# A change to a kernel

A Trainium2 kernel in Tile for eight cores. Each change is traced through the code before it is run; then its result is given, and at the end why.

## The inputs

From the reference program:

~~~python
D_MODEL = 1024
BATCH = 1
SEQ = 1024
DEPTH = 1
CHUNK = 64
SGU_BLOCK = 128
SGU_WIDTH = D_MODEL
SGU_GROUPS = 8
SGU_GROUP_DIM = SGU_WIDTH // SGU_GROUPS
RWKV_HEAD = 64
RWKV_WIDTH = D_MODEL
RWKV_HEADS = RWKV_WIDTH // RWKV_HEAD
DECAY_LORA = max(32, int(round(1.8 * D_MODEL ** 0.5 / 32)) * 32)
ICLR_LORA = max(32, int(round(1.8 * D_MODEL ** 0.5 / 32)) * 32)
GATE_LORA = max(32, int(round(0.6 * D_MODEL ** 0.8 / 32)) * 32)
D_FF = int(round(8 * D_MODEL / 3 / 128)) * 128
CONV_WIDTH = 3
LN_EPS = 1e-5
GN_EPS = 64e-5
ALPHA = (2.0 * DEPTH) ** 0.25
BETA = (8.0 * DEPTH) ** -0.25
SHIFT_W = 3 * RWKV_WIDTH + DECAY_LORA + ICLR_LORA + GATE_LORA
IN_COLS = 2 * SGU_WIDTH + SHIFT_W + 2 * D_MODEL
IN_SPLITS = [SGU_WIDTH, 2 * SGU_WIDTH, 2 * SGU_WIDTH + SHIFT_W]
RWKV_SPLITS = [RWKV_WIDTH, 2 * RWKV_WIDTH, 3 * RWKV_WIDTH, 3 * RWKV_WIDTH + DECAY_LORA,
               3 * RWKV_WIDTH + DECAY_LORA + ICLR_LORA]
_first_inputs = setup_float32
~~~

The reference program's inputs, by name, type and shape, before any split over the cores:

~~~text
x: bfloat16 [1, 1024, 1024]
ln_in_g: bfloat16 [1024]
ln_in_b: bfloat16 [1024]
w_in: bfloat16 [1, 1024, 7456]
b_gate: bfloat16 [1, 2048]
mu_shift: bfloat16 [1, 3360]
sgu_ln_g: bfloat16 [1, 1024]
sgu_ln_b: bfloat16 [1, 1024]
w_s: bfloat16 [1, 8, 128, 128]
b_s: bfloat16 [1, 8, 128]
w0: bfloat16 [1, 1024]
w2: bfloat16 [1, 64, 1024]
a0: bfloat16 [1, 1024]
a2: bfloat16 [1, 64, 1024]
g2: bfloat16 [1, 160, 1024]
k_k: bfloat16 [1, 1024]
k_a: bfloat16 [1, 1024]
r_k: bfloat16 [1, 16, 64]
lnx_g: bfloat16 [1, 1024]
lnx_b: bfloat16 [1, 1024]
w_o: bfloat16 [1, 1024, 1024]
ln1_g: bfloat16 [1, 1024]
ln1_b: bfloat16 [1, 1024]
w_up: bfloat16 [1, 1024, 5376]
conv_w: bfloat16 [1, 3, 2688]
conv_b: bfloat16 [1, 2688]
w_down: bfloat16 [1, 2688, 1024]
ln2_g: bfloat16 [1, 1024]
ln2_b: bfloat16 [1, 1024]
~~~

## The kernel

This version passes the check below. Parts that the changes do not touch are left out, as marked.

~~~python
import numpy as np
import ml_dtypes
from concourse import mybir
import concourse.bass as bass
F32 = mybir.dt.float32
BF = mybir.dt.bfloat16
AF = mybir.ActivationFunctionType
ALU = mybir.AluOpType
ALPHA = 2.0 ** 0.25
LN_EPS = 1e-5
GN_EPS = 64e-5
CDEC = 0.6065306597126334
ALL8 = ("core_a", "core_b", "hbm")
NF = 21
DFF = 2688
def input_shard_spec():
    s = {k: (None, ALL8) for k in ("sgu_ln_g", "sgu_ln_b", "w0", "a0", "k_k", "k_a", "lnx_g", "lnx_b")}
    s.update({k: (None, None, ALL8) for k in ("w2", "a2", "g2")})
    s["w_s"] = (None, ALL8, None, None)
    s["b_s"] = (None, ALL8, None)
    s["r_k"] = (None, ALL8, None)
    return s
# ... lines 23 to 38 left out
def kernel(tc, ins, outs):
    nc = tc.nc
    out = outs[0]
    V, A, G, P, S = nc.vector, nc.scalar, nc.gpsimd, nc.tensor, nc.sync
    groups = [list(range(8))]
    pid_s = S.partition_id()
    def load(o, i):
        return S.dma_start(out=o, in_=i if isinstance(i, bass.AP) else i[tuple(slice(None) for _ in i.shape)])
    import contextlib
    es = contextlib.ExitStack()
    with es:
        cst = es.enter_context(tc.sbuf_pool(name="cst", bufs=1))
        pj = es.enter_context(tc.psum_pool(name="pj", bufs=3))
        pr = es.enter_context(tc.psum_pool(name="pr", bufs=3))
        pz = es.enter_context(tc.psum_pool(name="pz", bufs=2))
        late = es.enter_context(tc.sbuf_pool(name="late", bufs=1))
        ph1 = contextlib.ExitStack()
        wts = ph1.enter_context(tc.sbuf_pool(name="wts", bufs=1))
        per = ph1.enter_context(tc.sbuf_pool(name="per", bufs=1))
        tmp = ph1.enter_context(tc.sbuf_pool(name="tmp", bufs=2))
        def PJ(dt=F32, shape=(128, 512)):
            return pj.tile(list(shape), dt, name="pjt", tag="pj")
        def PR(dt=F32, shape=(128, 512)):
            return pr.tile(list(shape), dt, name="prt", tag="pr")
        def PZ(shape=(128, 64)):
            return pz.tile(list(shape), F32, name="pzt", tag="pz")
        x2 = ins["x"][0]
        xall = [tmp.tile([128, 1024], BF, name="xb", tag="big", bufs=12) for _ in range(8)]
        pA = cst.tile([128, 128], BF, name="pA")
        pB = cst.tile([128, 128], BF, name="pB")
        pC = cst.tile([128, 128], BF, name="pC")
        pD = cst.tile([128, 128], BF, name="pD")
        for t in (pA, pD, pC, pB):
            V.memset(t[:], 0.0)
        ident = cst.tile([128, 128], BF, name="ident")
        G.memset(ident[:], 0.0)
        G.affine_select(out=ident[:], in_=ident[:], pattern=[[1, 128]], compare_op=ALU.not_equal, fill=1.0, base=0, channel_multiplier=-1)
        nhalf = cst.tile([128, 16], F32, name="nhalf")
        G.memset(nhalf[:], -0.5)
        ones1 = cst.tile([128, 128], BF, name="ones1")
        G.memset(ones1[:], 1.0)
        wi = ins["w_in"][0].rearrange("(k p) c -> p k c", p=128)
        wp = {}
        def load_w(nm, base):
            t = wts.tile([128, 8, 128], BF, name="w_" + nm)
            load(t[:], wi[:, :, bass.ds(pid_s * 128 + base, 128)])
            wp[nm] = t
        def xload(b):
            load(xall[b][:], x2[b * 128:(b + 1) * 128, :])
# ... lines 88 to 101 left out
        wlora = wts.tile([128, 8, 288], BF, name="wlora")
        LOFF = 2048 + 3072
# ... lines 104 to 106 left out
        tab = cst.tile([128, 1024], BF, name="tab")
        load(tab[:], nc.inline_tensor(_tables(), name="tabs"))
        w2p = cst.tile([128, 128], BF, name="w2p")
        a2p = cst.tile([128, 128], BF, name="a2p")
        w0r = cst.tile([1, 128], BF, name="w0r")
# ... lines 112 to 120 left out
        g2a = cst.tile([128, 128], BF, name="g2a")
        g2b = cst.tile([32, 128], BF, name="g2b")
# ... lines 123 to 131 left out
        wsr = cst.tile([128, 128], BF, name="wsr")
        load(wsr[:], ins["w_s"][0, 0])
        sgb = cst.tile([128, 128], BF, name="sgb")
        load(sgb[:], ins["sgu_ln_b"][:, :].broadcast_to([128, 128]))
        bsr = cst.tile([1, 128], BF, name="bsr")
# ... lines 137 to 139 left out
        xo = per.tile([128, 1024], BF, name="xo")
        load(xo[:], x2[bass.ds(pid_s * 128, 128), :])
        lnb0 = per.tile([128, 2, 1024], BF, name="lnb0")
        def load_bc(dst, nm):
            src = ins[nm].rearrange("(o c) -> o c", o=1) if len(ins[nm].shape) == 1 else ins[nm][:, :]
            load(dst, src.broadcast_to([128, 1024]))
        load_bc(lnb0[:, 0, :], "ln_in_g")
        load_bc(lnb0[:, 1, :], "ln_in_b")
        wo = late.tile([128, 8, 1024], BF, name="wo")
# ... lines 149 to 152 left out
        FCH = 3
        def load_up(pool, c, hv):
            t = pool.tile([128, 8, FCH * 128], BF, name="wup%d_%d" % (c, hv))
            o = hv * DFF + c * FCH * 128
            for q in range(2):
                load(t[:, q * 4:(q + 1) * 4, :], wur[:, q * 4:(q + 1) * 4, o:o + FCH * 128])
            for j in range(FCH):
                wupt[(hv, c * FCH + j)] = (t, j)
# ... lines 161 to 168 left out
        bone = tab[:, 448:576]
        cmat = tab[:, 576:640]
        moff = tab[:, 640:1024].rearrange("p (l t) -> p l t", l=6)
        pcol = cst.tile([128, 64], F32, name="pcol")
        pcd = cst.tile([128, 16], F32, name="pcd")
        pcb = cst.tile([128, 84], F32, name="pcb")
        dv = cst.tile([128, 16], F32, name="dv")
        C = lambda i: pcol[:, i:i + 1]
        D = lambda i: dv[:, i:i + 1]
        def cols(dst, src, lo, hi):
            ps = PR(BF, (128, 128))
            P.transpose(ps[:], src[:], ident[:])
            V.tensor_copy(dst[:, lo:hi], ps[:, lo:hi])
        def cols_A():
            cols(pcol, pA, 0, 9)
            V.tensor_scalar(dv[:, 0:6], pcol[:, 0:6], -1.0, 1.0, op0=ALU.mult, op1=ALU.add)
            V.tensor_scalar(dv[:, 6:7], C(6), 0.5, None, op0=ALU.mult)
            V.tensor_scalar(dv[:, 7:8], C(8), 0.5, None, op0=ALU.mult)
            V.tensor_scalar(dv[:, 8:9], C(8), -0.5, 1.0, op0=ALU.mult, op1=ALU.add)
        def cols_C():
            cols(pcol, pC, 9, 49)
            V.tensor_scalar(dv[:, 9:11], pcol[:, 12:14], 0.5, None, op0=ALU.mult)
            V.tensor_scalar(dv[:, 11:12], C(14), 0.5, None, op0=ALU.mult)
            cols(pcb, pB, 0, 84)
        xTp = per.tile([128, 8, 1032], BF, name="xTp")
        xT = xTp[:, :, 8:1032]
        V.memset(xTp[:, :, 7:8], 0.0)
        def ln_stats(src, pool, pfx):
            st = pool.tile([128, 2, 6], F32, name=pfx + "st")
            for q in range(2):
                V.bn_stats(st[:, q, :], src[:, q * 512:(q + 1) * 512])
            mv_ = pool.tile([128, 2], F32, name=pfx + "mv")
            V.bn_aggr(mv_[:], st[:].rearrange("p a b -> p (a b)"))
            rs = pool.tile([128, 1], F32, name=pfx + "rs")
            V.tensor_scalar(rs[:], mv_[:, 1:2], LN_EPS, None, op0=ALU.add)
            G.tensor_tensor(rs[:], rs[:], nhalf[:, 0:1], op=ALU.pow)
            return mv_, rs
        def ln_stats_act(src, pool, pfx):
            jk = tmp.tile([128, 1024], BF, name="jk", tag="big", bufs=12)
            mv_ = pool.tile([128, 2], F32, name=pfx + "mv")
            A.activation(jk[:], src, AF.Identity, scale=1.0 / 1024, accum_out=mv_[:, 0:1])
            ng = pool.tile([128, 1], F32, name=pfx + "ng")
            A.activation(ng[:], mv_[:, 0:1], AF.Copy, scale=-1.0)
            A.activation(jk[:], src, AF.Square, bias=ng[:], accum_out=mv_[:, 1:2])
            rs = pool.tile([128, 1], F32, name=pfx + "rs")
            V.tensor_scalar(rs[:], mv_[:, 1:2], 1.0 / 1024, LN_EPS, op0=ALU.mult, op1=ALU.add)
            G.tensor_tensor(rs[:], rs[:], nhalf[:, 0:1], op=ALU.pow)
            return mv_, rs
        ON_ACT = (1, 3, 5)
# ... lines 218 to 233 left out
        T5 = 512
        def proj(w, hf, m=128):
            ps = PJ()
            for k in range(8):
                P.matmul(ps[0:m, :], lhsT=w(k), rhs=xT[:, k, hf * T5:(hf + 1) * T5], start=k == 0, stop=k == 7)
            return ps
        last = {}
        def shift_mix(nm, w, i, hf, m=128):
            ps = proj(w, hf, m)
            o = tmp.tile([128, T5], BF, name="mx_" + nm)
            A.activation(o[0:m, :], ps[0:m, :], AF.Identity, scale=dv[0:m, i:i + 1])
            V.scalar_tensor_tensor(o[0:m, 1:T5], ps[0:m, 0:T5 - 1], pcol[0:m, i:i + 1], o[0:m, 1:T5], op0=ALU.mult, op1=ALU.add)
            if hf == 0:
                lt = per.tile([128, 1], F32, name="lt_" + nm)
                V.tensor_scalar(lt[0:m, :], ps[0:m, T5 - 1:T5], pcol[0:m, i:i + 1], None, op0=ALU.mult)
                last[nm] = lt
            else:
                V.tensor_tensor(o[0:m, 0:1], o[0:m, 0:1], last[nm][0:m, :], op=ALU.add)
            return o
        def c3(t):
            return t.rearrange("p (n t) -> p n t", t=64)
        def blk2(ps, n, lhs, rhs, start=True, stop=True):
            for h in range(2):
                sl = slice(64 * h, 64 * h + 64)
                P.matmul(ps(sl), lhsT=lhs(sl), rhs=rhs(sl), start=start, stop=stop, tile_position=(64 * h, 64 * h))
        Zt = per.tile([128, 17, 64], BF, name="Zt")
        V.memset(Zt[:, 0, :], 0.0)
        sgv = per.tile([128, 8, 128], BF, name="sgv")
        stv = per.tile([128, 8, 6], F32, name="stv")
        mixT = per.tile([128, 1024], BF, name="mixT")
        lo = per.tile([128, 3, 128], BF, name="lo")
        V.memset(lo[:, 2, :], 0.0)
        lg = per.tile([128, 8, 384], BF, name="lg")
        pid_p = P.partition_id()
        def lora_own():
            for j, (c0, m) in enumerate(((0, 128), (128, 128), (256, 32))):
                ps = PJ()
                for k in range(8):
                    P.matmul(ps[0:m, 0:129], lhsT=wlora[:, k, c0:c0 + m], rhs=xTp[:, k, bass.ds(pid_p * 128 + 7, 129)], start=k == 0, stop=k == 7)
                t = tmp.tile([128, 128], BF, name="lt")
                A.activation(t[0:m, :], ps[0:m, 1:129], AF.Identity, scale=dv[0:m, 3 + j:4 + j])
                V.scalar_tensor_tensor(t[0:m, :], ps[0:m, 0:128], pcol[0:m, 3 + j:4 + j], t[0:m, :], op0=ALU.mult, op1=ALU.add)
                if j == 0:
                    A.activation(lo[0:64, 0, :], t[0:64, :], AF.Tanh)
                    V.tensor_copy(lo[64:128, 0, :], t[64:128, :])
                else:
                    A.activation(t[0:m, :], t[0:m, :], AF.Tanh, scale=0.5)
                    V.tensor_scalar(lo[0:m, j, :], t[0:m, :], 0.25, 0.25, op0=ALU.mult, op1=ALU.add)
            with tc.collective(replica_groups=groups, shared_outs=[lg[:]], sems=1) as cc:
                (recv,) = cc.sems
                inc = cc.remote_dma_broadcast_einops(lg[:], lo[:].rearrange("p a b -> p (a b)"), remote_sem=recv, repeat="R p f -> S p R f")
                cc.wait_inc(recv, inc, acquire=[lg[:]])
        def bc_t(ap, n=8, w=64):
            return ap.unsqueeze(1).broadcast_to([128, n, w])
        def bc_n(ap, n=8, w=64):
            return ap.unsqueeze(2).broadcast_to([128, n, w])
        mixed = {}
        def rkv_proj(hf):
            for nm, i in (("k", 1), ("r", 0), ("v", 2)):
                mixed[nm, hf] = shift_mix(nm, lambda k: wp[nm][:, k, :], i, hf)
        def lgs(hf, j, m=128):
            return lg[0:m, hf * 4:(hf + 1) * 4, j * 128:(j + 1) * 128]
        def rwkv_half(hf):
            t0 = hf * T5
            kx, rx, vx = mixed["k", hf], mixed["r", hf], mixed["v", hf]
            psz = PR()
# ... lines 300 to 303 left out
            th = tmp.tile([128, T5], F32, name="th")
            A.activation(th[:], psz[:], AF.Tanh, scale=0.5)
            lw = tmp.tile([128, T5], BF, name="lw", tag="s", bufs=14)
            V.tensor_scalar(lw[:], th[:], 1.0, -0.5 * CDEC, op0=ALU.add, op1=ALU.mult)
            E1 = tmp.tile([128, T5], BF, name="E1")
            E0 = tmp.tile([128, T5], BF, name="E0", tag="s", bufs=14)
            E2 = tmp.tile([128, T5], BF, name="E2")
            PC = tmp.tile([128, 8], F32, name="PC")
# ... lines 312 to 323 left out
            psa = PR()
            P.matmul(psa[:], lhsT=a2p[:], rhs=lgs(hf, 0), start=True, stop=True)
            tha = tmp.tile([128, T5], BF, name="tha", tag="s", bufs=14)
            A.activation(tha[:], psa[:], AF.Tanh, scale=0.5, bias=D(6))
            kr = tmp.tile([128, T5], BF, name="kr", tag="s", bufs=14)
            V.tensor_scalar(kr[:], kx[:], C(7), None, op0=ALU.mult)
            sq = tmp.tile([128, T5], BF, name="sq", tag="s", bufs=14)
            A.activation(sq[:], kr[:], AF.Square)
            pss = PZ()
            for n in range(8):
                blk2(lambda s: pss[s, n:n + 1], n, lambda s: sq[s, n * 64:(n + 1) * 64], lambda s: ones1[s, 0:1])
            gam = tmp.tile([128, 8], F32, name="gam")
            V.tensor_scalar(gam[:], pss[:, 0:8], 1e-24, None, op0=ALU.max)
            V.reciprocal(gam[:], gam[:])
            gn = tmp.tile([128, 8], BF, name="gn")
            V.tensor_scalar(gn[:], gam[:], -1.0, None, op0=ALU.mult)
            mg = tmp.tile([128, 8, 2, 64], BF, name="mg", tag="big", bufs=12)
            for e in range(2):
                G.tensor_tensor(mg[:, :, e, :], bc_t(msk[:, e, :]), bc_n(gn[:]), op=ALU.mult)
            AR = tmp.tile([128, 8, 2, 64], BF, name="AR", tag="big", bufs=12)
            V.tensor_tensor(AR[:, :, 0, :], c3(kr[:]), c3(E0[:]), op=ALU.mult)
            ic = tmp.tile([128, T5], BF, name="ic", tag="s", bufs=14)
            V.tensor_scalar(ic[:], tha[:], 0.5, 0.5, op0=ALU.mult, op1=ALU.add)
            be = tmp.tile([128, T5], BF, name="be")
            V.tensor_tensor(be[:], kr[:], ic[:], op=ALU.mult)
            V.tensor_tensor(be[:], be[:], E2[:], op=ALU.mult)
            kf = tmp.tile([128, T5], BF, name="kf", tag="s", bufs=14)
            V.tensor_scalar(kf[:], tha[:], D(7), D(8), op0=ALU.mult, op1=ALU.add)
            kh = tmp.tile([128, T5], BF, name="kh")
            V.tensor_tensor(kh[:], kx[:], kf[:], op=ALU.mult)
            kt = tmp.tile([128, T5], BF, name="kt")
            V.tensor_tensor(kt[:], kh[:], E2[:], op=ALU.mult)
            V.tensor_tensor(AR[:, :, 1, :], c3(rx[:]), c3(E1[:]), op=ALU.mult)
            QA = tmp.tile([128, 8, 2, 64], BF, name="QA", tag="big", bufs=12)
            NA = tmp.tile([128, 8, 2, 64], BF, name="NA", tag="big", bufs=12)
# ... lines 359 to 369 left out
            def tok(src, rhs, nm):
                ps = PR()
                for n in range(8):
                    blk2(lambda s: ps[s, n * 64:(n + 1) * 64], n, lambda s: src(s, n), lambda s: rhs[s, :])
                return ps
            Rr = tmp.tile([128, 8, 128], BF, name="Rr", tag="big", bufs=12)
            ps = tok(lambda s, n: AR[s, n, 0, :], id64, "a")
            A.activation(Rr[:, :, 0:64], c3(ps[:]), AF.Copy)
            Bt = tmp.tile([128, 8, 64], BF, name="Bt")
            ps = tok(lambda s, n: be[s, n * 64:(n + 1) * 64], id64, "b")
            V.tensor_tensor(Bt[:], c3(ps[:]), bc_n(gn[:]), op=ALU.mult)
            Kt = tmp.tile([128, 8, 64], BF, name="Kt")
            ps = tok(lambda s, n: kt[s, n * 64:(n + 1) * 64], id64, "k")
            A.activation(Kt[:], c3(ps[:]), AF.Copy)
            Vt = tmp.tile([128, 8, 64], BF, name="Vt")
            ps = tok(lambda s, n: vx[s, n * 64:(n + 1) * 64], cmat, "v")
            A.activation(Vt[:], c3(ps[:]), AF.Copy)
            L = tmp.tile([128, 8, 64], BF, name="L")
            ps = tok(lambda s, n: QA[s, n, 0, :], id64, "l")
            A.activation(L[:], c3(ps[:]), AF.Copy)
            ps = PR()
# ... lines 391 to 393 left out
            Tt = tmp.tile([128, 8, 64], BF, name="Tt0", tag="s", bufs=14)
            V.tensor_tensor(Tt[:], QA[:, :, 0, :], bc_t(moff[:, 0, :]), op=ALU.mult)
            V.tensor_tensor(Tt[:], Tt[:], bc_t(id64), op=ALU.add)
            Tm = tmp.tile([128, 8, 64], BF, name="Tm0", tag="s", bufs=14)
            ps = tok(lambda s, n: Tt[s, n, :], id64, "t")
            A.activation(Tm[:], c3(ps[:]), AF.Copy)
            for l in range(1, 6):
                W = tmp.tile([128, 8, 64], BF, name="W%d" % (l % 2), tag="s", bufs=14)
                ps = PR()
                for n in range(8):
                    blk2(lambda s: ps[s, n * 64:(n + 1) * 64], n, lambda s: L[s, n, :], lambda s: Tt[s, n, :])
                V.tensor_tensor(W[:], c3(ps[:]), bc_t(moff[:, l, :]), op=ALU.mult)
                Tt2 = tmp.tile([128, 8, 64], BF, name="Tt%d" % (l % 2), tag="s", bufs=14)
                ps = PR()
                for n in range(8):
                    o_ = lambda s: ps[s, n * 64:(n + 1) * 64]
# ... lines 410 to 412 left out
                if l < 5:
                    Tm2 = tmp.tile([128, 8, 64], BF, name="Tm%d" % (l % 2), tag="s", bufs=14)
                    ps = PR()
                    for n in range(8):
                        o_ = lambda s: ps[s, n * 64:(n + 1) * 64]
# ... lines 418 to 420 left out
                    Tm = Tm2
                Tt = Tt2
            X = tmp.tile([128, 8, 128], BF, name="X", tag="big", bufs=12)
            for q in range(2):
# ... lines 425 to 429 left out
            MT = tmp.tile([128, 8, 64], BF, name="MT")
            ps = PR()
            for n in range(8):
                o_ = lambda s: ps[s, n * 64:(n + 1) * 64]
# ... lines 434 to 436 left out
            RA = tmp.tile([128, 8, 64], BF, name="RA")
            ps = PR()
            for n in range(8):
                blk2(lambda s: ps[s, n * 64:(n + 1) * 64], n, lambda s: X[s, n, 0:64], lambda s: QA[s, n, 1, :])
            V.tensor_tensor(RA[:], c3(ps[:]), AR[:, :, 1, :], op=ALU.add)
            for n in range(8):
                g = hf * 8 + n
                if g == 15:
                    break
                ps = PZ()
# ... lines 447 to 449 left out
                blk2(o_, n, lambda s: MT[s, n, :], lambda s: Zt[s, g, :], False, True)
                V.tensor_scalar(Zt[:, g + 1, :], ps[:, 0:64], PC[:, n:n + 1], None, op0=ALU.mult)
            psy = PR()
            for n in range(8):
                o_ = lambda s: psy[s, n * 64:(n + 1) * 64]
                blk2(o_, n, lambda s: X[s, n, 64:128], lambda s: QA[s, n, 1, :], True, False)
                blk2(o_, n, lambda s: Vt[s, n, :], lambda s: NA[s, n, 1, :], False, False)
                blk2(o_, n, lambda s: Zt[s, hf * 8 + n, :], lambda s: RA[s, n, :], False, True)
            y = tmp.tile([128, T5], BF, name="y", tag="s", bufs=14)
            A.activation(y[:], psy[:], AF.Copy)
            ysq = tmp.tile([128, T5], BF, name="ysq", tag="s", bufs=14)
            V.tensor_tensor(ysq[:], y[:], y[:], op=ALU.mult)
            psv = PZ()
            for n in range(8):
                blk2(lambda s: psv[s, n:n + 1], n, lambda s: ysq[s, n * 64:(n + 1) * 64], lambda s: ones1[s, 0:1])
            rsd = tmp.tile([128, 8], F32, name="rsd")
            V.tensor_scalar(rsd[:], psv[:, 0:8], 1.0 / 64, GN_EPS, op0=ALU.mult, op1=ALU.add)
            G.tensor_tensor(rsd[:], rsd[:], nhalf[:, 0:8], op=ALU.pow)
            Dg = tmp.tile([128, 8, 64], BF, name="Dg", tag="s", bufs=14)
# ... lines 469 to 472 left out
            V.tensor_scalar(y[:], y[:], C(10), C(11), op0=ALU.mult, op1=ALU.add)
            rkr = tmp.tile([128, T5], BF, name="rkr", tag="s", bufs=14)
            V.scalar_tensor_tensor(rkr[:], rx[:], C(9), kh[:], op0=ALU.mult, op1=ALU.mult)
            psb = PR()
            P.matmul(psb[:], lhsT=bone, rhs=rkr[:], start=True, stop=True)
            bn = tmp.tile([128, T5], BF, name="bn", tag="s", bufs=14)
            V.tensor_tensor(bn[:], vx[:], psb[:], op=ALU.mult)
            V.tensor_tensor(y[:], y[:], bn[:], op=ALU.add)
            psg = PR()
            P.matmul(psg[:], lhsT=g2a[:], rhs=lgs(hf, 1), start=True, stop=False)
            P.matmul(psg[:], lhsT=g2b[:], rhs=lgs(hf, 2, 32), start=False, stop=True)
            pgb = proj(lambda k: wp["gb"][:, k, :], hf)
            tgb = tmp.tile([128, T5], BF, name="tgb", tag="s", bufs=14)
            A.activation(tgb[:], pgb[:], AF.Tanh, scale=0.5, bias=D(10))
            gg = tmp.tile([128, T5], BF, name="gg", tag="s", bufs=14)
            V.scalar_tensor_tensor(gg[:], tgb[:], 1.0, psg[:], op0=ALU.add, op1=ALU.mult)
            V.tensor_tensor(mixT[:, t0:t0 + T5], y[:], gg[:], op=ALU.mult)
        def sgu_v(hf):
            for q in range(1):
                ps = PJ()
                for b in range(4):
                    blk = hf * 4 + b
                    for k in range(8):
                        P.matmul(ps[:, b * 128:(b + 1) * 128], lhsT=xT[:, k, blk * 128:(blk + 1) * 128], rhs=wp["sv"][:, k, :], start=k == 0, stop=k == 7)
                A.activation(sgv[:, hf * 4:(hf + 1) * 4, :].rearrange("p a b -> p (a b)"), ps[:], AF.Gelu)
                for b in range(4):
                    V.bn_stats(stv[:, hf * 4 + b, :], sgv[:, hf * 4 + b, :])
        def sgu_half(hf, rsv, mvv):
            t0 = hf * T5
            pu = proj(lambda k: wp["u"][:, k, :], hf)
            ug = tmp.tile([128, T5], BF, name="ug", tag="s", bufs=14)
            A.activation(ug[:], pu[:], AF.Gelu)
            pga = proj(lambda k: wp["ga"][:, k, :], hf)
            tga = tmp.tile([128, T5], BF, name="tga", tag="s", bufs=14)
            A.activation(tga[:], pga[:], AF.Tanh, scale=0.5, bias=D(9))
            psz = PJ()
            for b in range(4):
                blk = hf * 4 + b
                V.tensor_scalar(sgv[:, blk, :], sgv[:, blk, :], mvv[:, blk, 0:1], rsv[:, blk:blk + 1], op0=ALU.subtract, op1=ALU.mult)
                P.matmul(psz[:, b * 128:(b + 1) * 128], lhsT=sgv[:, blk, :], rhs=wsT[:], start=True, stop=True)
            zz = tmp.tile([128, T5], BF, name="zz")
            V.scalar_tensor_tensor(zz[:].rearrange("p (b t) -> p b t", b=4), psz[:].rearrange("p (b t) -> p b t", b=4), D(11),
                                   Cz[:].unsqueeze(1).broadcast_to([128, 4, 128]), op0=ALU.mult, op1=ALU.add)
            V.tensor_tensor(zz[:], zz[:], ug[:], op=ALU.mult)
            V.scalar_tensor_tensor(zz[:], tga[:], 1.0, zz[:], op0=ALU.add, op1=ALU.mult)
            return zz
        wsT = per.tile([128, 128], BF, name="wsT")
        Cz = per.tile([128, 128], F32, name="Cz")
        def sgu_consts():
            ps = PR(BF, (128, 128))
            P.transpose(ps[:], wsr[:], ident[:])
            V.tensor_copy(wsT[:], ps[:])
            V.memset(wsT[64:128, 0:64], 0.0)
            ps = PR(F32, (128, 128))
            P.matmul(ps[:], lhsT=sgb[:], rhs=wsT[:], start=True, stop=False)
            P.matmul(ps[:], lhsT=ones1[0:1, :], rhs=bsr[:], start=False, stop=True)
            V.tensor_scalar(Cz[:], ps[:], 0.5, None, op0=ALU.mult)
# ... lines 530 to 536 left out
        rwkv_half(0)
        sgu_v(0)
        sgu_v(1)
        sgu_consts()
        rst = per.tile([128, 8, 48], F32, name="rst")
        with tc.collective(replica_groups=groups, shared_outs=[rst[:]], sems=1) as cc:
            (recv,) = cc.sems
            inc = cc.remote_dma_broadcast_einops(rst[:], stv[:].rearrange("p a b -> p (a b)"), remote_sem=recv, repeat="R p f -> S p R f")
            cc.wait_inc(recv, inc, acquire=[rst[:]])
        mvv = per.tile([128, 8, 2], F32, name="mvv")
        for b in range(8):
            V.bn_aggr(mvv[:, b, :], rst[:, :, b * 6:(b + 1) * 6])
        rsv = per.tile([128, 8], F32, name="rsv")
        V.tensor_scalar(rsv[:], mvv[:, :, 1], LN_EPS, None, op0=ALU.add)
        G.tensor_tensor(rsv[:], rsv[:], nhalf[:, 0:8], op=ALU.pow)
        zzs = [sgu_half(hf, rsv, mvv) for hf in range(2)]
        rwkv_half(1)
        for hf in range(2):
            V.tensor_tensor(mixT[:, hf * T5:(hf + 1) * T5], mixT[:, hf * T5:(hf + 1) * T5], zzs[hf][:], op=ALU.add)
        xa = cst.tile([128, 1024], F32, name="xa")
        mvo, rso = ln_stats(xo[:], per, "lo")
        V.tensor_scalar(xa[:], xo[:], mvo[:, 0:1], rso[:], op0=ALU.subtract, op1=ALU.mult)
        G.tensor_tensor(xa[:], xa[:], lnb0[:, 0, :], op=ALU.mult)
        G.tensor_tensor(xa[:], xa[:], lnb0[:, 1, :], op=ALU.add)
        mk = cst.tile([128, 8, 128], BF, name="mk")
# ... lines 562 to 565 left out
        ph1.close()
        per = es.enter_context(tc.sbuf_pool(name="per2", bufs=1, reuse_waits="tile"))
        for c in range(4, 7):
            load_up(per, c, 1)
            load_up(per, c, 0)
        wdn = per.tile([128, NF, 1024], BF, name="wdn")
# ... lines 572 to 574 left out
        lnbc = per.tile([128, 4, 1024], BF, name="lnbc")
        for i, nm in enumerate(("ln1_g", "ln1_b", "ln2_g", "ln2_b")):
            load_bc(lnbc[:, i, :], nm)
        tmp = es.enter_context(tc.sbuf_pool(name="tmp2", bufs=3))
        h1 = per.tile([128, 1024], F32, name="h1", tag="hh")
# ... lines 580 to 585 left out
        x1n = per.tile([128, 1024], BF, name="x1n")
        V.tensor_scalar(x1n[:], h1[:], mv1[:, 0:1], rs1[:], op0=ALU.subtract, op1=ALU.mult)
        x1T = per.tile([128, 8, 130], BF, name="x1T")
# ... lines 589 to 599 left out
        hs = per.tile([128, 16], BF, name="hs")
        V.tensor_copy(hs[:].rearrange("p (k t) -> p k t", k=8), x1T[:, :, 128:130])
        hr = per.tile([128, 9, 16], BF, name="hr")
# ... lines 603 to 609 left out
        x1r = per.tile([128, 1024], F32, name="x1r")
        G.tensor_tensor(x1r[:], x1n[:], lnbc[:, 0, :], op=ALU.mult)
        G.tensor_tensor(x1r[:], x1r[:], lnbc[:, 1, :], op=ALU.add)
        vT = per.tile([128, NF, 128], BF, name="vT")
        hT = per.tile([128, NF, 128], BF, name="hT")
        W_ = lambda i, f: pcb[:, i * NF + f:i * NF + f + 1]
        def wsl(hv, f, k):
            t, j = wupt[(hv, f)]
            return t[:, k, j * 128:(j + 1) * 128]
        def val(f):
            ps = PR(F32, (128, 128))
            for k in range(8):
                P.matmul(ps[:], lhsT=wsl(1, f, k), rhs=x1T[:, k, 2:130], start=k == 0, stop=k == 7)
            A.activation(vT[:, f, :], ps[:], AF.Copy)
        def gate(f):
            ps = PJ(F32, (128, 130))
            for k in range(8):
                P.matmul(ps[:], lhsT=wsl(0, f, k), rhs=x1T[:, k, :], start=k == 0, stop=k == 7)
            t = tmp.tile([128, 128], F32, name="cv")
            A.activation(t[:], ps[:, 2:130], AF.Identity, scale=W_(2, f), bias=W_(3, f))
            V.scalar_tensor_tensor(t[:], ps[:, 1:129], W_(1, f), t[:], op0=ALU.mult, op1=ALU.add)
            V.scalar_tensor_tensor(t[:], ps[:, 0:128], W_(0, f), t[:], op0=ALU.mult, op1=ALU.add)
            ge = tmp.tile([128, 128], BF, name="ge")
            A.activation(ge[:], t[:], AF.Gelu)
            V.tensor_tensor(hT[:, f, :], ge[:], vT[:, f, :], op=ALU.mult)
        LEAD = 6
# ... lines 636 to 641 left out
        h2 = per.tile([128, 1024], F32, name="h2", tag="hh")
# ... lines 643 to 648 left out
        yo = per.tile([128, 1024], BF, name="yo")
# ... lines 650 to 652 left out
        yall = per.tile([128, 8, 1024], BF, name="yall")
# ... lines 654 to 659 left out
~~~

## The check

Each version is built for the chip and then run in the instruction-level simulator with its race detector on. The run must end, and the outputs must be finite and agree with the reference within bounds. A version can fail by a data race, a semaphore race, a deadlock, NaN or inf, wrong values, a read of memory that it has not written, or a refusal by the build. The simulator fills memory that was never written with NaN and refuses most reads of bytes that still belong to an earlier tile. Tile gives a tile its slot at its first write; tiles of one tag take their slots in the order in which the code first writes them, while other ready work may be reordered; a deadlock over slots is found when the kernel is built. The race detector takes semaphore waits and drains, with what follows from them, as order. Queue order serves between TensorE's matmuls and transposes, except in the row-tile case below; on another engine it does not order a compute instruction's write after an earlier compute instruction's read, whatever the distance. It also counts as data races, when nothing orders them, two engines on one PSUM bank and 32-partition quadrant, reads included; two matmuls from different row tiles of one tiling mode into one bank and quadrant; and two Pool instructions in which different Q7 cores both read or both write the same 16 partitions, the cores being counted from each operand's start partition. A wait on an engine's compute instruction covers its earlier compute instructions. Most reads of SBUF or PSUM bytes last written under another tensor's name are refused, padding included.

## Change 1, to the kernel above

~~~diff
--- before.py
+++ after.py
@@ -48,8 +48,8 @@
     es = contextlib.ExitStack()
     with es:
         cst = es.enter_context(tc.sbuf_pool(name="cst", bufs=1))
-        pj = es.enter_context(tc.psum_pool(name="pj", bufs=3))
-        pr = es.enter_context(tc.psum_pool(name="pr", bufs=3))
+        pj = es.enter_context(tc.psum_pool(name="pj", bufs=2))
+        pr = es.enter_context(tc.psum_pool(name="pr", bufs=4))
         pz = es.enter_context(tc.psum_pool(name="pz", bufs=2))
         late = es.enter_context(tc.sbuf_pool(name="late", bufs=1))
         ph1 = contextlib.ExitStack()
@@ -139,12 +139,9 @@
         load(pB[63:84, :], ins["conv_b"].rearrange("o (a b) -> (o a) b", b=128))
         xo = per.tile([128, 1024], BF, name="xo")
         load(xo[:], x2[bass.ds(pid_s * 128, 128), :])
-        lnb0 = per.tile([128, 2, 1024], BF, name="lnb0")
         def load_bc(dst, nm):
             src = ins[nm].rearrange("(o c) -> o c", o=1) if len(ins[nm].shape) == 1 else ins[nm][:, :]
             load(dst, src.broadcast_to([128, 1024]))
-        load_bc(lnb0[:, 0, :], "ln_in_g")
-        load_bc(lnb0[:, 1, :], "ln_in_b")
         wo = late.tile([128, 8, 1024], BF, name="wo")
         wur = ins["w_up"][0].rearrange("(k p) c -> p k c", p=128)
         wdr = ins["w_down"][0].rearrange("(f p) c -> p f c", p=128)
@@ -232,6 +229,7 @@
                 else:
                     V.tensor_scalar(dst, ps[:], pcd[:, k:k + 1], pcd[:, 8 + k:9 + k], op0=ALU.mult, op1=ALU.add)
         T5 = 512
+        NS = 14
         def proj(w, hf, m=128):
             ps = PJ()
             for k in range(8):
@@ -293,6 +291,50 @@
                 mixed[nm, hf] = shift_mix(nm, lambda k: wp[nm][:, k, :], i, hf)
         def lgs(hf, j, m=128):
             return lg[0:m, hf * 4:(hf + 1) * 4, j * 128:(j + 1) * 128]
+        add_, mul_, khs = {}, {}, {}
+        def fill(hf):
+            pgb = proj(lambda k: wp["gb"][:, k, :], hf)
+            tgb = tmp.tile([128, T5], BF, name="tgb", tag="s", bufs=NS)
+            A.activation(tgb[:], pgb[:], AF.Tanh, scale=0.5, bias=D(10))
+            yield
+            psg = PR()
+            P.matmul(psg[:], lhsT=g2a[:], rhs=lgs(hf, 1), start=True, stop=False)
+            P.matmul(psg[:], lhsT=g2b[:], rhs=lgs(hf, 2, 32), start=False, stop=True)
+            gg = tmp.tile([128, T5], BF, name="gg", tag="s", bufs=NS)
+            V.scalar_tensor_tensor(gg[:], tgb[:], 1.0, psg[:], op0=ALU.add, op1=ALU.mult)
+            mul_[hf] = tmp.tile([128, T5], BF, name="mul")
+            V.tensor_scalar(mul_[hf][:], gg[:], C(10), None, op0=ALU.mult)
+            yield
+            rkr = tmp.tile([128, T5], BF, name="rkr", tag="s", bufs=NS)
+            V.scalar_tensor_tensor(rkr[:], mixed["r", hf][:], C(9), khs[hf][:], op0=ALU.mult, op1=ALU.mult)
+            yield
+            psb = PR()
+            P.matmul(psb[:], lhsT=bone, rhs=rkr[:], start=True, stop=True)
+            bn = tmp.tile([128, T5], BF, name="bn")
+            V.tensor_tensor(bn[:], mixed["v", hf][:], psb[:], op=ALU.mult)
+            V.scalar_tensor_tensor(bn[:], bn[:], C(11), gg[:], op0=ALU.add, op1=ALU.mult)
+            yield
+            pu = proj(lambda k: wp["u"][:, k, :], hf)
+            ug = tmp.tile([128, T5], BF, name="ug", tag="s", bufs=NS)
+            A.activation(ug[:], pu[:], AF.Gelu)
+            yield
+            pga = proj(lambda k: wp["ga"][:, k, :], hf)
+            tga = tmp.tile([128, T5], BF, name="tga", tag="s", bufs=NS)
+            A.activation(tga[:], pga[:], AF.Tanh, scale=0.5, bias=D(9))
+            yield
+            V.scalar_tensor_tensor(ug[:], tga[:], 1.0, ug[:], op0=ALU.add, op1=ALU.mult)
+            psz = PJ()
+            for b in range(4):
+                blk = hf * 4 + b
+                V.tensor_scalar(sgv[:, blk, :], sgv[:, blk, :], mvv[:, blk, 0:1], rsv[:, blk:blk + 1], op0=ALU.subtract, op1=ALU.mult)
+                P.matmul(psz[:, b * 128:(b + 1) * 128], lhsT=sgv[:, blk, :], rhs=wsT[:], start=True, stop=True)
+            zz = tmp.tile([128, T5], BF, name="zz")
+            V.scalar_tensor_tensor(zz[:].rearrange("p (b t) -> p b t", b=4), psz[:].rearrange("p (b t) -> p b t", b=4), D(11),
+                                   Cz[:].unsqueeze(1).broadcast_to([128, 4, 128]), op0=ALU.mult, op1=ALU.add)
+            yield
+            V.tensor_tensor(zz[:], zz[:], ug[:], op=ALU.mult)
+            V.tensor_tensor(zz[:], zz[:], bn[:], op=ALU.add)
+            add_[hf] = zz
         def rwkv_half(hf):
             t0 = hf * T5
             kx, rx, vx = mixed["k", hf], mixed["r", hf], mixed["v", hf]
@@ -303,10 +345,10 @@
                 P.matmul(o_, lhsT=ones1[0:1, :], rhs=w0r[:], start=False, stop=True)
             th = tmp.tile([128, T5], F32, name="th")
             A.activation(th[:], psz[:], AF.Tanh, scale=0.5)
-            lw = tmp.tile([128, T5], BF, name="lw", tag="s", bufs=14)
+            lw = tmp.tile([128, T5], BF, name="lw", tag="s", bufs=NS)
             V.tensor_scalar(lw[:], th[:], 1.0, -0.5 * CDEC, op0=ALU.add, op1=ALU.mult)
             E1 = tmp.tile([128, T5], BF, name="E1")
-            E0 = tmp.tile([128, T5], BF, name="E0", tag="s", bufs=14)
+            E0 = tmp.tile([128, T5], BF, name="E0", tag="s", bufs=NS)
             E2 = tmp.tile([128, T5], BF, name="E2")
             PC = tmp.tile([128, 8], F32, name="PC")
             for q in range(2):
@@ -321,13 +363,15 @@
                 A.activation(o3(E0), pv[:, :, 1, :], AF.Exp)
                 A.activation(o3(E1), pv[:, :, 0, :], AF.Exp)
                 A.activation(PC[:, q * 4:(q + 1) * 4].rearrange("p (b e) -> p b e", b=2), pv[:, :, 0, :].rearrange("p b (e t) -> p b e t", e=2)[:, :, :, 63], AF.Exp)
+            yield
             psa = PR()
             P.matmul(psa[:], lhsT=a2p[:], rhs=lgs(hf, 0), start=True, stop=True)
-            tha = tmp.tile([128, T5], BF, name="tha", tag="s", bufs=14)
+            tha = tmp.tile([128, T5], BF, name="tha", tag="s", bufs=NS)
             A.activation(tha[:], psa[:], AF.Tanh, scale=0.5, bias=D(6))
-            kr = tmp.tile([128, T5], BF, name="kr", tag="s", bufs=14)
+            kr = tmp.tile([128, T5], BF, name="kr", tag="s", bufs=NS)
             V.tensor_scalar(kr[:], kx[:], C(7), None, op0=ALU.mult)
-            sq = tmp.tile([128, T5], BF, name="sq", tag="s", bufs=14)
+            yield
+            sq = tmp.tile([128, T5], BF, name="sq", tag="s", bufs=NS)
             A.activation(sq[:], kr[:], AF.Square)
             pss = PZ()
             for n in range(8):
@@ -340,20 +384,24 @@
             mg = tmp.tile([128, 8, 2, 64], BF, name="mg", tag="big", bufs=12)
             for e in range(2):
                 G.tensor_tensor(mg[:, :, e, :], bc_t(msk[:, e, :]), bc_n(gn[:]), op=ALU.mult)
+            yield
             AR = tmp.tile([128, 8, 2, 64], BF, name="AR", tag="big", bufs=12)
             V.tensor_tensor(AR[:, :, 0, :], c3(kr[:]), c3(E0[:]), op=ALU.mult)
-            ic = tmp.tile([128, T5], BF, name="ic", tag="s", bufs=14)
+            ic = tmp.tile([128, T5], BF, name="ic", tag="s", bufs=NS)
             V.tensor_scalar(ic[:], tha[:], 0.5, 0.5, op0=ALU.mult, op1=ALU.add)
             be = tmp.tile([128, T5], BF, name="be")
             V.tensor_tensor(be[:], kr[:], ic[:], op=ALU.mult)
             V.tensor_tensor(be[:], be[:], E2[:], op=ALU.mult)
-            kf = tmp.tile([128, T5], BF, name="kf", tag="s", bufs=14)
+            yield
+            kf = tmp.tile([128, T5], BF, name="kf", tag="s", bufs=NS)
             V.tensor_scalar(kf[:], tha[:], D(7), D(8), op0=ALU.mult, op1=ALU.add)
             kh = tmp.tile([128, T5], BF, name="kh")
+            khs[hf] = kh
             V.tensor_tensor(kh[:], kx[:], kf[:], op=ALU.mult)
             kt = tmp.tile([128, T5], BF, name="kt")
             V.tensor_tensor(kt[:], kh[:], E2[:], op=ALU.mult)
             V.tensor_tensor(AR[:, :, 1, :], c3(rx[:]), c3(E1[:]), op=ALU.mult)
+            yield
             QA = tmp.tile([128, 8, 2, 64], BF, name="QA", tag="big", bufs=12)
             NA = tmp.tile([128, 8, 2, 64], BF, name="NA", tag="big", bufs=12)
             for (dst, st_, useg) in ((QA, be, True), (NA, kt, False)):
@@ -367,6 +415,7 @@
                     m_ = (mg[:, q * 4:(q + 1) * 4].rearrange("p n e t -> p n (e t)") if useg
                           else tab[:, 256:384].unsqueeze(1).broadcast_to([128, 4, 128]))
                     V.tensor_tensor(dv_, pv, m_, op=ALU.mult)
+            yield
             def tok(src, rhs, nm):
                 ps = PR()
                 for n in range(8):
@@ -375,35 +424,44 @@
             Rr = tmp.tile([128, 8, 128], BF, name="Rr", tag="big", bufs=12)
             ps = tok(lambda s, n: AR[s, n, 0, :], id64, "a")
             A.activation(Rr[:, :, 0:64], c3(ps[:]), AF.Copy)
+            yield
             Bt = tmp.tile([128, 8, 64], BF, name="Bt")
             ps = tok(lambda s, n: be[s, n * 64:(n + 1) * 64], id64, "b")
             V.tensor_tensor(Bt[:], c3(ps[:]), bc_n(gn[:]), op=ALU.mult)
+            yield
             Kt = tmp.tile([128, 8, 64], BF, name="Kt")
             ps = tok(lambda s, n: kt[s, n * 64:(n + 1) * 64], id64, "k")
             A.activation(Kt[:], c3(ps[:]), AF.Copy)
+            yield
             Vt = tmp.tile([128, 8, 64], BF, name="Vt")
             ps = tok(lambda s, n: vx[s, n * 64:(n + 1) * 64], cmat, "v")
             A.activation(Vt[:], c3(ps[:]), AF.Copy)
+            yield
             L = tmp.tile([128, 8, 64], BF, name="L")
             ps = tok(lambda s, n: QA[s, n, 0, :], id64, "l")
             A.activation(L[:], c3(ps[:]), AF.Copy)
+            yield
             ps = PR()
             for n in range(8):
                 blk2(lambda s: ps[s, n * 64:(n + 1) * 64], n, lambda s: NA[s, n, 0, :], lambda s: Vt[s, n, :])
             A.activation(Rr[:, :, 64:128], c3(ps[:]), AF.Copy)
-            Tt = tmp.tile([128, 8, 64], BF, name="Tt0", tag="s", bufs=14)
+            yield
+            Tt = tmp.tile([128, 8, 64], BF, name="Tt0", tag="s", bufs=NS)
             V.tensor_tensor(Tt[:], QA[:, :, 0, :], bc_t(moff[:, 0, :]), op=ALU.mult)
             V.tensor_tensor(Tt[:], Tt[:], bc_t(id64), op=ALU.add)
-            Tm = tmp.tile([128, 8, 64], BF, name="Tm0", tag="s", bufs=14)
+            yield
+            Tm = tmp.tile([128, 8, 64], BF, name="Tm0", tag="s", bufs=NS)
             ps = tok(lambda s, n: Tt[s, n, :], id64, "t")
             A.activation(Tm[:], c3(ps[:]), AF.Copy)
             for l in range(1, 6):
-                W = tmp.tile([128, 8, 64], BF, name="W%d" % (l % 2), tag="s", bufs=14)
+                yield
+                W = tmp.tile([128, 8, 64], BF, name="W%d" % (l % 2), tag="s", bufs=NS)
                 ps = PR()
                 for n in range(8):
                     blk2(lambda s: ps[s, n * 64:(n + 1) * 64], n, lambda s: L[s, n, :], lambda s: Tt[s, n, :])
                 V.tensor_tensor(W[:], c3(ps[:]), bc_t(moff[:, l, :]), op=ALU.mult)
-                Tt2 = tmp.tile([128, 8, 64], BF, name="Tt%d" % (l % 2), tag="s", bufs=14)
+                yield
+                Tt2 = tmp.tile([128, 8, 64], BF, name="Tt%d" % (l % 2), tag="s", bufs=NS)
                 ps = PR()
                 for n in range(8):
                     o_ = lambda s: ps[s, n * 64:(n + 1) * 64]
@@ -411,7 +469,7 @@
                     blk2(o_, n, lambda s: id64[s, :], lambda s: Tt[s, n, :], False, True)
                 A.activation(Tt2[:], c3(ps[:]), AF.Copy)
                 if l < 5:
-                    Tm2 = tmp.tile([128, 8, 64], BF, name="Tm%d" % (l % 2), tag="s", bufs=14)
+                    Tm2 = tmp.tile([128, 8, 64], BF, name="Tm%d" % (l % 2), tag="s", bufs=NS)
                     ps = PR()
                     for n in range(8):
                         o_ = lambda s: ps[s, n * 64:(n + 1) * 64]
@@ -420,6 +478,7 @@
                     A.activation(Tm2[:], c3(ps[:]), AF.Copy)
                     Tm = Tm2
                 Tt = Tt2
+            yield
             X = tmp.tile([128, 8, 128], BF, name="X", tag="big", bufs=12)
             for q in range(2):
                 ps = PR()
@@ -427,6 +486,7 @@
                     n = q * 4 + n4
                     blk2(lambda s: ps[s, n4 * 128:(n4 + 1) * 128], n, lambda s: Tt[s, n, :], lambda s: Rr[s, n, :])
                 A.activation(X[:, q * 4:(q + 1) * 4, :], ps[:].rearrange("p (n e) -> p n e", n=4), AF.Copy)
+            yield
             MT = tmp.tile([128, 8, 64], BF, name="MT")
             ps = PR()
             for n in range(8):
@@ -434,59 +494,51 @@
                 blk2(o_, n, lambda s: X[s, n, 0:64], lambda s: Bt[s, n, :], True, False)
                 blk2(o_, n, lambda s: id64[s, :], lambda s: id64[s, :], False, True)
             A.activation(MT[:], c3(ps[:]), AF.Copy)
+            yield
             RA = tmp.tile([128, 8, 64], BF, name="RA")
             ps = PR()
             for n in range(8):
                 blk2(lambda s: ps[s, n * 64:(n + 1) * 64], n, lambda s: X[s, n, 0:64], lambda s: QA[s, n, 1, :])
             V.tensor_tensor(RA[:], c3(ps[:]), AR[:, :, 1, :], op=ALU.add)
+            yield
             for n in range(8):
                 g = hf * 8 + n
                 if g == 15:
                     break
+                if n:
+                    yield
                 ps = PZ()
                 o_ = lambda s: ps[s, 0:64]
                 blk2(o_, n, lambda s: Bt[s, n, :], lambda s: X[s, n, 64:128], True, False)
                 blk2(o_, n, lambda s: Kt[s, n, :], lambda s: Vt[s, n, :], False, False)
                 blk2(o_, n, lambda s: MT[s, n, :], lambda s: Zt[s, g, :], False, True)
                 V.tensor_scalar(Zt[:, g + 1, :], ps[:, 0:64], PC[:, n:n + 1], None, op0=ALU.mult)
+            yield
             psy = PR()
             for n in range(8):
                 o_ = lambda s: psy[s, n * 64:(n + 1) * 64]
                 blk2(o_, n, lambda s: X[s, n, 64:128], lambda s: QA[s, n, 1, :], True, False)
                 blk2(o_, n, lambda s: Vt[s, n, :], lambda s: NA[s, n, 1, :], False, False)
                 blk2(o_, n, lambda s: Zt[s, hf * 8 + n, :], lambda s: RA[s, n, :], False, True)
-            y = tmp.tile([128, T5], BF, name="y", tag="s", bufs=14)
+            y = tmp.tile([128, T5], BF, name="y", tag="s", bufs=NS)
             A.activation(y[:], psy[:], AF.Copy)
-            ysq = tmp.tile([128, T5], BF, name="ysq", tag="s", bufs=14)
+            yield
+            ysq = tmp.tile([128, T5], BF, name="ysq", tag="s", bufs=NS)
             V.tensor_tensor(ysq[:], y[:], y[:], op=ALU.mult)
             psv = PZ()
             for n in range(8):
                 blk2(lambda s: psv[s, n:n + 1], n, lambda s: ysq[s, n * 64:(n + 1) * 64], lambda s: ones1[s, 0:1])
+            V.tensor_tensor(y[:], y[:], mul_[hf][:], op=ALU.mult)
             rsd = tmp.tile([128, 8], F32, name="rsd")
             V.tensor_scalar(rsd[:], psv[:, 0:8], 1.0 / 64, GN_EPS, op0=ALU.mult, op1=ALU.add)
             G.tensor_tensor(rsd[:], rsd[:], nhalf[:, 0:8], op=ALU.pow)
-            Dg = tmp.tile([128, 8, 64], BF, name="Dg", tag="s", bufs=14)
+            yield
+            Dg = tmp.tile([128, 8, 64], BF, name="Dg", tag="s", bufs=NS)
             V.tensor_tensor(Dg[:], bc_t(id64), bc_n(rsd[:]), op=ALU.mult)
             psr = PR()
             P.matmul(psr[:], lhsT=bone, rhs=Dg[:].rearrange("p a b -> p (a b)"), start=True, stop=True)
             V.tensor_tensor(y[:], y[:], psr[:], op=ALU.mult)
-            V.tensor_scalar(y[:], y[:], C(10), C(11), op0=ALU.mult, op1=ALU.add)
-            rkr = tmp.tile([128, T5], BF, name="rkr", tag="s", bufs=14)
-            V.scalar_tensor_tensor(rkr[:], rx[:], C(9), kh[:], op0=ALU.mult, op1=ALU.mult)
-            psb = PR()
-            P.matmul(psb[:], lhsT=bone, rhs=rkr[:], start=True, stop=True)
-            bn = tmp.tile([128, T5], BF, name="bn", tag="s", bufs=14)
-            V.tensor_tensor(bn[:], vx[:], psb[:], op=ALU.mult)
-            V.tensor_tensor(y[:], y[:], bn[:], op=ALU.add)
-            psg = PR()
-            P.matmul(psg[:], lhsT=g2a[:], rhs=lgs(hf, 1), start=True, stop=False)
-            P.matmul(psg[:], lhsT=g2b[:], rhs=lgs(hf, 2, 32), start=False, stop=True)
-            pgb = proj(lambda k: wp["gb"][:, k, :], hf)
-            tgb = tmp.tile([128, T5], BF, name="tgb", tag="s", bufs=14)
-            A.activation(tgb[:], pgb[:], AF.Tanh, scale=0.5, bias=D(10))
-            gg = tmp.tile([128, T5], BF, name="gg", tag="s", bufs=14)
-            V.scalar_tensor_tensor(gg[:], tgb[:], 1.0, psg[:], op0=ALU.add, op1=ALU.mult)
-            V.tensor_tensor(mixT[:, t0:t0 + T5], y[:], gg[:], op=ALU.mult)
+            V.tensor_tensor(mixT[:, t0:t0 + T5], y[:], add_[hf][:], op=ALU.add)
         def sgu_v(hf):
             for q in range(1):
                 ps = PJ()
@@ -497,25 +549,6 @@
                 A.activation(sgv[:, hf * 4:(hf + 1) * 4, :].rearrange("p a b -> p (a b)"), ps[:], AF.Gelu)
                 for b in range(4):
                     V.bn_stats(stv[:, hf * 4 + b, :], sgv[:, hf * 4 + b, :])
-        def sgu_half(hf, rsv, mvv):
-            t0 = hf * T5
-            pu = proj(lambda k: wp["u"][:, k, :], hf)
-            ug = tmp.tile([128, T5], BF, name="ug", tag="s", bufs=14)
-            A.activation(ug[:], pu[:], AF.Gelu)
-            pga = proj(lambda k: wp["ga"][:, k, :], hf)
-            tga = tmp.tile([128, T5], BF, name="tga", tag="s", bufs=14)
-            A.activation(tga[:], pga[:], AF.Tanh, scale=0.5, bias=D(9))
-            psz = PJ()
-            for b in range(4):
-                blk = hf * 4 + b
-                V.tensor_scalar(sgv[:, blk, :], sgv[:, blk, :], mvv[:, blk, 0:1], rsv[:, blk:blk + 1], op0=ALU.subtract, op1=ALU.mult)
-                P.matmul(psz[:, b * 128:(b + 1) * 128], lhsT=sgv[:, blk, :], rhs=wsT[:], start=True, stop=True)
-            zz = tmp.tile([128, T5], BF, name="zz")
-            V.scalar_tensor_tensor(zz[:].rearrange("p (b t) -> p b t", b=4), psz[:].rearrange("p (b t) -> p b t", b=4), D(11),
-                                   Cz[:].unsqueeze(1).broadcast_to([128, 4, 128]), op0=ALU.mult, op1=ALU.add)
-            V.tensor_tensor(zz[:], zz[:], ug[:], op=ALU.mult)
-            V.scalar_tensor_tensor(zz[:], tga[:], 1.0, zz[:], op0=ALU.add, op1=ALU.mult)
-            return zz
         wsT = per.tile([128, 128], BF, name="wsT")
         Cz = per.tile([128, 128], F32, name="Cz")
         def sgu_consts():
@@ -534,30 +567,48 @@
         lora_own()
         rkv_proj(1)
         cols_C()
-        rwkv_half(0)
         sgu_v(0)
         sgu_v(1)
-        sgu_consts()
         rst = per.tile([128, 8, 48], F32, name="rst")
         with tc.collective(replica_groups=groups, shared_outs=[rst[:]], sems=1) as cc:
             (recv,) = cc.sems
             inc = cc.remote_dma_broadcast_einops(rst[:], stv[:].rearrange("p a b -> p (a b)"), remote_sem=recv, repeat="R p f -> S p R f")
             cc.wait_inc(recv, inc, acquire=[rst[:]])
+        sgu_consts()
         mvv = per.tile([128, 8, 2], F32, name="mvv")
-        for b in range(8):
-            V.bn_aggr(mvv[:, b, :], rst[:, :, b * 6:(b + 1) * 6])
         rsv = per.tile([128, 8], F32, name="rsv")
-        V.tensor_scalar(rsv[:], mvv[:, :, 1], LN_EPS, None, op0=ALU.add)
-        G.tensor_tensor(rsv[:], rsv[:], nhalf[:, 0:8], op=ALU.pow)
-        zzs = [sgu_half(hf, rsv, mvv) for hf in range(2)]
-        rwkv_half(1)
-        for hf in range(2):
-            V.tensor_tensor(mixT[:, hf * T5:(hf + 1) * T5], mixT[:, hf * T5:(hf + 1) * T5], zzs[hf][:], op=ALU.add)
+        def sgu_stats():
+            for b in range(8):
+                V.bn_aggr(mvv[:, b, :], rst[:, :, b * 6:(b + 1) * 6])
+            V.tensor_scalar(rsv[:], mvv[:, :, 1], LN_EPS, None, op0=ALU.add)
+            G.tensor_tensor(rsv[:], rsv[:], nhalf[:, 0:8], op=ALU.pow)
+        def run(gens):
+            live = list(gens)
+            rnd = 0
+            while live:
+                for it in list(live):
+                    g_, st_, ev = it
+                    if rnd >= st_ and (rnd - st_) % ev == 0:
+                        try:
+                            next(g_)
+                        except StopIteration:
+                            live.remove(it)
+                rnd += 1
+        def fills():
+            sgu_stats()
+            yield
+            for hf in range(2):
+                yield from fill(hf)
+                yield
+        run([(rwkv_half(0), 0, 1), (rwkv_half(1), 9, 1), (fills(), 20, 1)])
+        lnb0 = [tmp.tile([128, 1024], BF, name="lnb0", tag="big", bufs=12) for _ in range(2)]
+        load_bc(lnb0[0][:], "ln_in_g")
+        load_bc(lnb0[1][:], "ln_in_b")
         xa = cst.tile([128, 1024], F32, name="xa")
         mvo, rso = ln_stats(xo[:], per, "lo")
         V.tensor_scalar(xa[:], xo[:], mvo[:, 0:1], rso[:], op0=ALU.subtract, op1=ALU.mult)
-        G.tensor_tensor(xa[:], xa[:], lnb0[:, 0, :], op=ALU.mult)
-        G.tensor_tensor(xa[:], xa[:], lnb0[:, 1, :], op=ALU.add)
+        G.tensor_tensor(xa[:], xa[:], lnb0[0][:], op=ALU.mult)
+        G.tensor_tensor(xa[:], xa[:], lnb0[1][:], op=ALU.add)
         mk = cst.tile([128, 8, 128], BF, name="mk")
         with tc.collective(replica_groups=groups, shared_outs=[mk[:]], sems=1) as cc:
             (recv,) = cc.sems
~~~

### Trace

1. Hunks in order.
   - PSUM pools: `pj` goes 3 to 2, `pr` 3 to 4, `pz` stays 2.
   - `lnb0` leaves `per`. It returns late as two `[128, 1024]` tiles of tag "big" in `tmp`.
   - `NS = 14` names the existing depth of tag "s".
   - A new generator `fill(hf)` takes the gate, bonus and `sgu_half` work. It adds tags "mul" and "bn" (default bufs 2) and the dicts `add_`, `mul_`, `khs`.
   - `rwkv_half` becomes a generator with yields. Its tail uses `mul_[hf]` and `add_[hf]`.
   - `sgu_half` goes, the stats collective moves before `sgu_consts()`, and `run` interleaves three generators.

2. Space. PSUM is 2 + 4 + 2 = 8 banks of one tile each, which is the eight banks per partition that the Trainium skill gives. In SBUF, `lnb0` frees 2 × 1024 × 2 = 4096 bytes. "mul" adds 2 × 512 × 2 = 2048 and "bn" adds 2048, having left tag "s". The late `lnb0` tiles use existing "big" slots of 2048 bytes. `zz` was already two slots. The net change is 0 bytes.

3. Schedule by hand. In `rwkv_half`, step 0 builds E0/E1/E2/PC, 1 `tha`/`kr`, 2 `sq`..`mg`, 3 `AR`/`be`, 4 `kh`/`kt`, 5 `QA`/`NA`, 6 `Rr`, 7 `Bt`, 8 `Kt`, 9 `Vt`, 10 `L`, 11 second half of `Rr`, 12 `Tt`, 13 `Tm`. Loop l=1 takes 14 and 15, l=3 takes 18 and 19, l=5 takes 22 and 23. Then 24 `X`, 25 `MT`, 26 `RA`, 27 to 34 the chain n=0..7, 35 `psy`, 36 `ysq` with `mul_`, 37 the write of `mixT`. Half 0 starts at round 0, half 1 at round 9, `fills` at round 20.

4. Is each dict entry set before it is read? `fills` runs `sgu_stats` in round 20 and `pgb` in 21. It sets `mul_[0]` in 22, reads `khs[0]` in 23, and sets `add_[0]` in 28. For half 1, `pgb` is round 29, `mul_[1]` 30, `khs[1]` 31 and `add_[1]` 36. Half 0 reads `mul_[0]` in 36 and `add_[0]` in 37. Half 1 reads them in 45 - 1 = 44 and 45. `khs[1]` is set in round 9 + 4 = 13. All reads find tiles already written in code order.

5. Could half 1 read `Zt` before half 0 writes it? `Zt[:, g + 1, :]` for g=7 is written in round 34. Half 1's n=0, with `Zt[s, g, :]` at g=8, is round 36. Its n=6 is round 42, where `Zt[:, 15, :]` is written; n=7 gives g=15 and breaks. `psy` then reads 8..15 in round 43. The order in code is write before read, and Tile's tracking puts the semaphores there.

6. Do the late-bound lambdas mix tiles? `ps` and `n` are locals of each generator, and `blk2` calls the lambdas before returning. No yield falls between a lambda and its use; in the chain the yield stands before `ps = PZ()`. Closed there.

7. Tag "s", 14 slots.
   - Half 0 early: `E0` lives rounds 0 to 3, `tha` 1 to 4, `kr` 1 to 3, with `sq`, `ic`, `kf` dead in their step.
   - In the doubling loop one half holds at most `Tt`, `Tm`, `W`, `Tt2`, `Tm2`, five.
   - `fills` holds at most two: `tgb` and `gg`, `gg` and `rkr`, or `ug` and `tga`.
   - Worst case is 5 + 5 + 2 = 12. The steps are also sequential, so less is live at once.
   - Even under rotation, where tile i needs tile i-14 gone, the longest lives are short. `ug` from 25 to 28 sees only half 1's `W`, `Tt`, `Tm`, `W` and similar, plus `tga`. The count stays under 14.

8. Tag "big", 12 slots. Per half there are `mg`, `AR`, `QA`, `NA`, `Rr`, `X`: twelve for both. The earlier `xb` and `jk` tiles belong to the input layer norm; its body `ln_in_half` is left out, but `xT` it feeds precedes this. The two `lnb0` tiles come after `run`, when all readers of the twelve stand earlier in code, so slots come free. Their DMA waits on the releases, and `G.tensor_tensor(xa...)` reads the tile names just written.

9. Named tags with two slots: `kh`, `kt`, `be`, `E1`, `E2`, `PC`, `gn`, `Bt`, `Kt`, `Vt`, `L`, `MT`, `RA`, `mul`, `bn`, `zz`, `mx_k`, `mx_r` and `mx_v` are each created once per half. Both halves live together and nothing takes a third slot.

10. PSUM lifetimes. Is a bank held over a yield? `psg`, `psb`, `pgb`, `pu`, `pga`, `psz`, `psy`, `pss`, `psv`, and each chain `ps` are written and read in one step. So the earliest unfinished instruction always gets its slot when earlier ones drain, and no cycle arises from `pj` at 2. Live tiles never share a bank. `blk2` puts h=0 on partitions 0 to 63 and h=1 on 64 to 127, so the two row tiles never meet in a quadrant, and accumulation groups stay contiguous within their columns.

11. Collective. `stv` is completed by `sgu_v(0)` and `sgu_v(1)` before it, `rst` is a fresh tile of `per`, and `cc.wait_inc(recv, inc, acquire=[rst[:]])` stands before `sgu_stats`. Removing `rwkv_half(0)` between the `lg` and `rst` collectives removes no wait, since each keeps its own `recv`. `sgu_consts` touches only `wsr`, `sgb`, `bsr`, `wsT` and `Cz`, so placing it later is free. `sgv` is normalised in place after `mvv` and `rsv`, and `bn_stats` has already read it.

12. Arithmetic. Old: `((y·r·C10 + C11) + bn)·gg + zz`. New: `y·(gg·C10)·r + (bn + C11)·gg + zz`. These are equal. `ysq` reads `y` before `y *= mul_` in code order, so the variance comes from the raw `y`. `ug` absorbs `(tga + 1)` before `zz *= ug`, the same product. Extra bf16 roundings are a few per element. `mixT` now gets the sum directly, so the removed closing loop is covered.

13. Operand legality. `V.scalar_tensor_tensor(gg..., psg)`, `tensor_tensor(bn, v, psb)` and `zz` with `psz` each take one PSUM tensor input, and the rest start at partition 0. No Pool instruction touches PSUM; the Pool operations all start at partition 0, so each core keeps its own 16 partitions.

14. Weighing. No certain or possible fault was found. The riskiest new access is half 1's read of `Zt[:, 8, :]`, closed by the start offset 9 exceeding the 7 rounds from n=0 to n=7. Next is `add_[0]`, set in 28 and read in 37. The version is forecast to pass, with residual doubt in slot handling and rounding.

Verdict before the run: it passes the check (chance of passing: 86 in 100).

### Result

The version passed the check.

## Why change 1 passed

A near version read memory that it had not written, or went out of bounds:

~~~text
concourse.bass_interp.WorkerFailure: Worker process crashed during simulation: 1 (exit code 1), 2 (exit code 1), 3 (exit code 1), 4 (exit code 1), 5 (exit code 1), 6 (exit code 1), 7 (exit code 1), 8 (exit code 1)
Worker 1 raised RuntimeError: Attempt to read data for sbuf tensor Zt_243 (id: 53) accessed memory that's uninitialized
(The other workers' errors are in this exception's `raised`, and on stderr.)
~~~

From that version to this one:

~~~diff
--- before.py
+++ after.py
@@ -601,5 +601,5 @@
                 yield from fill(hf)
                 yield
-        run([(rwkv_half(0), 0, 1), (rwkv_half(1), 1, 1), (fills(), 12, 1)])
+        run([(rwkv_half(0), 0, 1), (rwkv_half(1), 9, 1), (fills(), 20, 1)])
         lnb0 = [tmp.tile([128, 1024], BF, name="lnb0", tag="big", bufs=12) for _ in range(2)]
         load_bc(lnb0[0][:], "ln_in_g")
~~~

The riskiest access is the second half's first read of the state, `Zt[s, g, :]` with `g = 8`. Its writer is the first half's `V.tensor_scalar(Zt[:, g + 1, :], ...)` at `g = 7`.

`run` sets the order in which the code issues these instructions, and Tile derives its dependencies from that order. A read issued before its writer therefore gets no wait on it; this rule comes from the code and the language's dependency tracking. Counting yields, chain trip n falls in a generator's step 27 + n. Half 0 writes `Zt[:, 8, :]` in round 34.

With `(rwkv_half(1), 9, 1)`, half 1 reads it in round 36, after the write. Half 0 comes first in the list, so any start of at least 7 keeps the order.

The near version starts half 1 in round 1, so it reads block 8 in round 28, when half 0 has just written `Zt[:, 2, :]`. The only other writer of `Zt` printed is the memset of block 0. The message names `Zt_243` as uninitialized, which fits. It does not name the instruction, so block 8 is likely the first bytes refused.

The start of `fills()` also differs, 12 against 20. `fills()` never touches `Zt`, and by count `add_[0]` is then set in round 20 and read in 37, so it is not the cause (not run by itself).

On a chip. No chip run of this version is shown, and a pass in the simulator leaves that open.

The trace in hindsight. The forecast was right, and step 5 decided it: write of `Zt[:, 8, :]` in round 34, read in round 36. Recounting the yields confirms steps 3 and 4, including 28 and 36 for `add_` and 37 and 45 for its reads.

Step 11 is false in "touches only `wsr`, `sgb`, `bsr`, `wsT` and `Cz`": `sgu_consts` also reads `ident` and `ones1` and takes two `PR()` tiles. The order stays sound, since both constants are written earlier.

Steps 8 and 10 rest partly on left-out lines: the layer norm that uses `xb`, and the bodies around `QA` and the first `psz`. The pass settles the doubts of step 14 about slots and rounding for the check's inputs.

To carry over. When Python generators interleave two halves that share a carried state, count yields to the last write of the first half and the first read of the second, and check that the start offset issues the write first.
